# A change to a kernel

A Trainium2 kernel in raw Bass. Each change is traced through the code before it is run; then its result is given, and at the end why.

## The inputs

From the reference program:

~~~python
D_MODEL = 1024
BATCH = 1
SEQ = 256
DEPTH = 1
GRID_W = 64
CTX_LEN = 256
N_MIXERS = 2
CONV_WIDTH = 3
GLA_HEADS = 4
GLA_DK_TOT = D_MODEL // 2
GLA_DV_TOT = D_MODEL
GLA_DK = GLA_DK_TOT // GLA_HEADS
GLA_DV = GLA_DV_TOT // GLA_HEADS
GLA_GATE_RANK = 16
GLA_TAU = 16.0
GLA_CHUNK = 64
D_FF = -(-8 * D_MODEL // (3 * 256)) * 256
N_ADA = 6
EPS = 1e-6
DEPTH_2 = 2
D_FF_2 = 2816
N_NORMS = 6
HEAD_DIM = 64
CONV_CH = 512
CONV_K = 31
SWA_HQ = 8
SWA_HKV = 2
SWA_G = SWA_HQ // SWA_HKV
WINDOW = 128
BLK = 128
FOX_H = 16
AB_IN = 2 * CONV_CH + SWA_HQ * HEAD_DIM + 2 * SWA_HKV * HEAD_DIM
AB_OUT = CONV_CH + SWA_HQ * HEAD_DIM
FOX_IN = 3 * FOX_H * HEAD_DIM + FOX_H
FOX_OUT = FOX_H * HEAD_DIM
NEG = -1e30
_drawn_inputs = setup_inputs
def setup_inputs(seed=0):
    out = dict(first_inputs(seed))
    for name, value in second_inputs(seed + 1).items():
        if name != "x":
            out[name + "_2"] = value
    return out
def setup_inputs(seed=0):
    import zlib
    import numpy as np
    out = dict(_drawn_inputs(seed))
    spreads = {}
    factors = {'norm1_g': 3.016, 'norm2_g': 6.493, 'conv_ln_b_2': 2.976}
    for name, (base, spread) in spreads.items():
        noise = np.random.default_rng([zlib.crc32(name.encode()), seed]).standard_normal(out[name].shape)
        drawn = base * np.exp(spread * noise) if base else spread * noise
        out[name] = __import__('jax').numpy.asarray(drawn.astype(out[name].dtype))
    for name, factor in factors.items():
        out[name] = (out[name] * factor).astype(out[name].dtype)
    return out
~~~

## The kernel

This version passes the check below. Parts that the changes do not touch are left out, as marked.

~~~python
from contextlib import ExitStack
import concourse.bass as bass
from concourse import mybir
ALU = mybir.AluOpType
ACT = mybir.ActivationFunctionType
F32 = mybir.dt.float32
F32R = mybir.dt.float32r
AX_X = mybir.AxisListType.X
P = 128
SEQ = 256
TOKT = SEQ // P
D = 1024
KT = D // P
EPS = 1e-6
NEG = -1e30
SLOT = 2048
NSLOT = 3
# ... lines 18 to 32 left out
CONV, FFN0, FFN1, AB, FFN2, FFN3, FOX, FFN4 = range(8)
UNITS = {CONV: 16, AB: 11, FOX: 16}
BASE = {}
_n = 0
for _s in range(8):
    BASE[_s] = _n
    _n += UNITS.get(_s, FFN_UNITS)
TOTAL = _n
C_CONVW, C_CB, C_LNG, C_LNB, C_PRE = 0, 24, 28, 32, 36
# ... lines 42 to 46 left out
HALF = D // 2
QUARTER = D // 4
# ... lines 49 to 53 left out
NORMED = (CONV, FFN0, AB, FOX)
FOLDED = (FFN1, FFN2, FFN3, FFN4)
# ... lines 56 to 58 left out
def xn_count(s, t):
    return 2 * NORMED.index(s) + t + 1
# ... lines 61 to 63 left out
STAT_Y = 18
# ... lines 65 to 67 left out
LATE = [BASE[s] + 1 for s in range(FFN0, FFN4 + 1)]
def gain_column(n):
    for i, s in enumerate(FOLDED):
        o = n - BASE[s]
# ... lines 72 to 75 left out
def block_program(nc, out, **w):
# ... lines 77 to 85 left out
    def ffn_weights(s):
# ... lines 87 to 90 left out
        layer, half = {FFN1: (0, 0), FFN2: (0, 1), FFN3: (1, 0), FFN4: (1, 1)}[s]
# ... lines 92 to 94 left out
    def norm_row(layer, i):
        return w["norm_g_2"][layer, i:i + 1, :].to_broadcast([P, D])
    PRE_ROW = {FFN1: (0, 0), AB: (0, 2), FFN2: (0, 4), FFN3: (1, 0), FOX: (1, 2), FFN4: (1, 4)}
    POST_ROW = {FFN1: (0, 1), AB: (0, 3), FFN2: (0, 5), FFN3: (1, 1), FOX: (1, 3), FFN4: (1, 5)}
    with ExitStack() as ctx:
        def sb(name, shape, dt=F32):
            return ctx.enter_context(nc.sbuf_tensor(name, shape, dt))
        def sem(name):
            return ctx.enter_context(nc.semaphore(name))
        ps = ctx.enter_context(nc.psum_tensor("ps", [P, 8, 512], F32))
        raw = sb("raw", [P, NSLOT, SLOT])
        w_hi = sb("w_hi", [P, NSLOT, SLOT], F32R)
        w_lo = sb("w_lo", [P, NSLOT, SLOT], F32R)
        x = sb("x_sb", [P, TOKT, D])
        tmp = sb("tmp", [P, TOKT, D])
        xn = sb("xn", [P, TOKT, D])
        xT_hi = sb("xT_hi", [P, KT, SEQ], F32R)
        xT_lo = sb("xT_lo", [P, KT, SEQ], F32R)
        yT_hi = sb("yT_hi", [P, KT, SEQ], F32R)
        yT_lo = sb("yT_lo", [P, KT, SEQ], F32R)
        act_pair = sb("act_pair", [P, 2 * TOKT, FCH])
        sil = act_pair[:, 0:TOKT, :]
        hid = act_pair[:, TOKT:2 * TOKT, :]
        hT_hi = sb("hT_hi", [P, 2, SEQ], F32R)
        hT_lo = sb("hT_lo", [P, 2, SEQ], F32R)
        rows = sb("rows", [P, 4, D])
        ident = sb("ident", [P, P])
        ones = sb("ones", [P, P])
        upper = sb("upper", [P, P])
        par_rows = sb("par_rows", [P, 2, P])
        par = sb("par", [P, N_PAR])
        cw31 = sb("cw31", [P, P])
        mask32 = sb("mask32", [P, 32])
        cond = sb("cond", [P, KT])
        eps = sb("eps", [P, 1])
        warm = sb("warm", [P, 28])
        mod = sb("mod", [P, 2, KT])
        stat = sb("stat", [P, 3, 32])
        sinks = sb("sinks", [P, SWA_HQ])
        soft = sb("soft", [P, 8, 64])
        zf = sb("zf", [P, 8, 2 * FOX_H])
        zf_raw = sb("zf_raw", [P, KT, FOX_H])
        cT = sb("cT", [P, SEQ])
        arena = sb("arena", [P, 11776])
        def part(at, *shape):
            n = 1
            for k in shape:
                n *= k
            assert at + n <= 11776
# ... lines 144 to 149 left out
        rows_flat = rows[:, :, :].rearrange("p r d -> p (r d)")
        quarter_raw = [[part(4096 * q + 2048 * a, 4, 2, QUARTER) for a in range(2)] for q in range(2)]
        quarter_raw.append([rows_flat[:, 2048 * a:2048 * a + 2048].rearrange("p (k s c) -> p k s c", k=4, s=2) for a in range(2)])
        quarter_raw.append([b[:, :, :].rearrange("p t (u s c) -> p (t u) s c", u=2, s=2) for b in (tmp, xn)])
        ada_v_raw = part(0, 2, 2, D)
        ada_p_raw = [part(4096, 2, D), xn[:, :, :]]
        ada_acc = part(6144, D)
        mod_raw = [ada_v_raw[:, 0, :, :], ada_v_raw[:, 1, :, :], rows[:, 2:4, :], tmp[:, :, :]]
        half_sum = act_pair[:, 0:TOKT, :].rearrange("p t c -> p (t c)")
        scale2_sum = act_pair[:, TOKT:2 * TOKT, :].rearrange("p t c -> p (t c)")
        cond_rows = part(11296, P)[0:KT, :]
        cond32 = part(11424, KT, 32)
        sel = part(11680, 3)
        gate_c = part(7168, CCT, SEQ)
        u_pad = part(8192, CCT, SEQ // GRID_W, GRID_W + 2)
        conv_acc = part(9248, CCT, SEQ)
        conv_y = part(10272, CCT, SEQ)
        xnT = part(9248, KT, SEQ)
        alibi = part(0, SWA_HQ, 384)
        rep = part(3072, 4, CCT, REP_W)
        sig = part(7616, TOKT, CONV_CH)
        acc31 = part(7616, CCT, SEQ)
        p_ab = part(8640, 2, 2, 384)
        pT_ab = part(10176, 2, 2, 384)
        ln_y = part(8640, TOKT, CONV_CH)
        ab_y = part(10176, CCT, SEQ)
        ab_rows = rows[:, 2:4, :].rearrange("p a d -> p (a d)")
# ... lines 177 to 181 left out
        tap_w = [b[:, :, :].rearrange("p t d -> p (t d)").rearrange("p (m g c) -> p m g c", m=TAPM // 2, g=CG)
                 for b in (xn, tmp)]
        q_fox = part(0, KT, SEQ)
        k_fox = part(2048, KT, SEQ)
        decay = part(4096, FOX_H, 384)
        zf_hi, zf_lo = [v[:, 4:8, :].rearrange("p k c -> p (k c)").rearrange("p (k c) -> p k c", k=KT) for v in (yT_hi, yT_lo)]
        zf_4 = part(7168, 4, SEQ)
        pT_fox = part(10240, 2, 2, 384)
        v_fox = tmp
        p_fox = xn[:, :, :].rearrange("p t d -> p (t d)")[:, 0:1536].rearrange(
            "p (b h s) -> p b h s", b=2, h=2)
        q_of = {AB: q_ab, FOX: q_fox}
        p_of = {AB: p_ab, FOX: p_fox}
        pT_of = {AB: pT_ab, FOX: pT_fox}
# ... lines 196 to 201 stand in the diff
        par_landed = sem("par_landed")
        quarter_landed = [[sem(f"quarter_landed{q}{a}") for a in range(2)] for q in range(4)]
        part_landed = [sem(f"part_landed{i}") for i in range(NSLOT)]
        part_hi = sem("part_hi")
        part_lo = sem("part_lo")
        xnT_first = sem("xnT_first")
        rest_landed = sem("rest_landed")
        half_ps = sem("half_ps")
# ... lines 210 to 228 left out
        ada_p_landed = [sem(f"ada_p_landed{i}") for i in range(2)]
        ada_p_bias = sem("ada_p_bias")
        ada_p_done = sem("ada_p_done")
        ada_ps = sem("ada_ps")
        ada_row_a = sem("ada_row_a")
        ada_row_v = sem("ada_row_v")
        tap_cleared = sem("tap_cleared")
        g2_row_landed = sem("g2_row_landed")
        y_tok0 = sem("y_tok0")
        y_sq = sem("y_sq")
        y_std = sem("y_std")
        y_rstd = sem("y_rstd")
        x_sq = sem("x_sq")
        x_std = sem("x_std")
        x_rstd = sem("x_rstd")
        x_mid = sem("x_mid")
        gained = sem("gained")
        gain_sq = sem("gain_sq")
        both_sq = sem("both_sq")
        gain_ok = sem("gain_ok")
        t_done = sem("t_done")
        x_new = sem("x_new")
# ... lines 251 to 309 left out
        def slot_of(n):
            return n % NSLOT
        def weight_count(n):
            return n + 1
# ... lines 314 to 317 left out
        def y_unit(b):
            return BASE[b] + UNITS.get(b, FFN_UNITS) - 1
        first_item = {AB: 0, FOX: 4}
        out_kt = {AB: 4, FOX: 0}
# ... lines 322 to 329 left out
        def ffn_index(s):
            return (FFN0, FFN1, FFN2, FFN3, FFN4).index(s)
        block = ctx.enter_context(nc.Block())
        @block.sync
        def _(sp):
            def load(n, j, dst_src):
# ... lines 336 to 338 left out
                for dst, src in dst_src:
                    sp.dma_start(dst, src).then_inc(landed[slot_of(n)], 16)
            def columns(n, wd, k0, c0, width, kts=4):
                dst = raw[:, slot_of(n), 0:kts * width].rearrange("p (k c) -> p k c", k=kts)
                h = kts // 2
                return [(dst[:, i:i + h, :], wd[:, k0 + i:k0 + i + h, c0:c0 + width]) for i in (0, h)]
            def pair_rows(n, wd, k):
                dst = raw[:, slot_of(n), :].rearrange("p (k c) -> p k c", k=2)
                return [(dst[:, i:i + 1, :], wd[:, bass.ds(k + i, 1), :]) for i in range(2)]
            def up_unit(n, gate, up, k0, c0):
                dst = raw[:, slot_of(n), :].rearrange("p (k h c) -> p k h c", k=4, h=2)
                return [(dst[:, :, i, :], wd[:, k0:k0 + 4, bass.ds(c0, FCH)]) for i, wd in enumerate((gate, up))]
            def load_rows(s):
# ... lines 352 to 354 left out
                post = w["final_g"].rearrange("(a d) -> a d", a=1).to_broadcast([P, D]) if s == FFN0 \
                    else norm_row(*POST_ROW[s])
                sp.dma_start(rows[:, 1, :], post).then_inc(rows_landed, 16)
                if s + 1 in NORMED:
                    sp.dma_start(rows[:, 0, :], norm_row(*PRE_ROW[s + 1])).then_inc(rows_landed, 16)
# ... lines 360 to 377 left out
            def load_mod(q):
# ... lines 379 to 383 left out
                sp.dma_start(mod_raw[q % 4], ada_w[:, k:k + 2, section * D:(section + 1) * D]).then_inc(mod_landed[q % 4], 16)
# ... lines 385 to 392 left out
            def load_part(i, a):
# ... lines 394 to 397 left out
                sp.dma_start(dst, src).then_inc((landed if a else part_landed)[slot_of(n + i)], 16)
# ... lines 399 to 422 left out
            sp.dma_start(rows[:, 0, :], w["norm2_g"].to_broadcast([P, D])).then_inc(g2_row_landed, 16)
# ... lines 424 to 435 left out
            sp.dma_start(zf_raw[:, :, :], fox_in[:, :, 3 * D:3 * D + FOX_H]).then_inc(misc_landed, 16)
# ... lines 437 to 484 left out
        def _(pe):
# ... lines 486 to 525 left out
            def first_units(s, banks):
# ... lines 527 to 537 left out
                fresh_lo(s, n, 0, 1, banks[1]).then_inc(w_used, 1)
            def second_unit(s, bank):
                fresh_hi(s, BASE[s] + 1, 1, 1, bank)
                fresh_lo(s, BASE[s] + 1, 1, 1, bank).then_inc(w_used, 1)
# ... lines 542 to 561 left out
            def ffn(s):
# ... lines 563 to 567 left out
                def chunk(n_a, j_hid, j, first):
# ... lines 569 to 571 left out
                    up_part(n_a, 0, 1, j).then_inc(w_used, 1)
                    turn_hid(s, j_hid)
                    up_part(n_a + 1, 4, 0, j).then_inc(up_tok0, 1)
                    up_part(n_a + 1, 4, 1, j).then_inc(w_used, 1)
                    pe.wait_ge(hT_ok, NCH * f + j_hid + 1)
                    down_part(n_a + 2, hT_hi, hT_lo, 0, 0, first, False, j)
                    down_part(n_a + 2, hT_hi, hT_lo, 0, 1, first, False, j).then_inc(w_used, 1)
# ... lines 579 to 588 left out
                up_part(last - 3, 0, 1).then_inc(w_used, 1)
                turn_hid(s, NCH - 2)
                up_part(last - 2, 4, 0).then_inc(up_tok0, 1)
                up_part(last - 2, 4, 1).then_inc(w_used, 1)
# ... lines 593 to 601 left out
                down_part(last, yT_hi, yT_lo, 0, 0, False, True).then_inc(y_tok0, 1)
                down_part(last - 1, hT_hi, hT_lo, 0, 1, False, False).then_inc(w_used, 1)
# ... lines 604 to 606 left out
                down_part(last, yT_hi, yT_lo, 0, 1, False, True, ks=(1,)).then_inc(w_used, 1)
                if s + 1 in NORMED:
                    keep_warm(WARM_NORMED)
            def channel_ks(i, bank, u, hi, lo, k):
# ... lines 611 to 615 left out
                if k == 3:
                    mm.then_inc(w_used, 1)
# ... lines 618 to 621 left out
            def channel_part(i, k):
# ... lines 623 to 625 left out
                if k == 3:
                    pe.wait_ge(raw_done, weight_count(i))
# ... lines 628 to 667 left out
            def pair_part(n, h, bank):
# ... lines 669 to 674 left out
                if h == 1:
                    mm.then_inc(w_used, 1)
# ... lines 677 to 774 left out
            for i, tk in ((0, 0), (0, 1), (1, 0), (1, 1), (2, 0), (3, 0), (2, 1), (3, 1)):
                pe.wait_ge(yT_ok, i // 2 + 1)
                mm = down_part(n + 12 + i, yT_hi, yT_lo, 2 * i, tk, i == 0, i == 3)
                if tk:
                    mm.then_inc(w_used, 1)
                elif i == 3:
                    mm.then_inc(y_tok0, 1)
# ... lines 782 to 795 left out
            token_part(n + 2, 0, 7, 1).then_inc(w_used, 1)
# ... lines 797 to 802 left out
            token_part(n + 3, 1, 7, 1).then_inc(w_used, 1)
# ... lines 804 to 811 left out
            mm.then_inc(w_used, 1)
# ... lines 813 to 868 left out
            down_part(n + 7, yT_hi, yT_lo, 4, 1, True, False).then_inc(w_used, 1)
            down_part(n + 8, yT_hi, yT_lo, 6, 1, False, False).then_inc(w_used, 1)
            pe.wait_ge(yT_ok, 3)
            down_part(n + 9, yT_hi, yT_lo, 0, 0, False, False)
            down_part(n + 10, yT_hi, yT_lo, 2, 0, False, True).then_inc(y_tok0, 1)
            down_part(n + 9, yT_hi, yT_lo, 0, 1, False, False).then_inc(w_used, 1)
            down_part(n + 10, yT_hi, yT_lo, 2, 1, False, True, ks=(0,))
            turn_x(FFN2, 0)
            down_part(n + 10, yT_hi, yT_lo, 2, 1, False, True, ks=(1,)).then_inc(w_used, 1)
            ffn(FFN2)
            ffn(FFN3)
            n = BASE[FOX]
            def value_part(u, t):
                mm = token_part(n + u, u % 2, 4 + 2 * (u // 2) + t, t)
                if t == 1:
                    mm.then_inc(w_used, 1)
# ... lines 885 to 888 left out
            def distance_rows(quad):
# ... lines 890 to 892 left out
                for i in (2 * quad, 2 * quad + 1):
                    for g in range(2):
                        h = 2 * i + g
                        r = slice(32 * (h % 4), 32 * (h % 4) + FOX_H)
# ... lines 897 to 899 left out
            first_units(FOX, (4, 5))
            pe.wait_ge(xT_ok, 4 * FOX + 4)
# ... lines 902 to 923 left out
            def out_part(u, t, ks=(0, 1)):
# ... lines 925 to 928 left out
                if t == 1:
                    mm.then_inc(w_used, 1)
                elif u == 15:
                    mm.then_inc(y_tok0, 1)
# ... lines 933 to 938 left out
            for i in range(FOX_H // 2):
                if i:
                    turn_probs(FOX, i - 1)
                pe.wait_ge(evac_a, EVAC_AB + 2 + 2 * (i // 2 + 1))
                scores(FOX, i)
                half(2 * i + 1)
                if i:
                    head_outputs(FOX, i - 1)
                half(2 * i + 2)
            turn_probs(FOX, 7)
            out_part(14, 1, ks=(0,))
            head_outputs(FOX, 7)
# ... lines 951 to 958 left out
        def _(act):
# ... lines 960 to 964 left out
            def split(n, j=0, wait_used=True):
                v = weight_count(n) - 1
                if n >= TOTAL:
                    return
                act.wait_ge(landed[slot_of(n)], landed_count(n) + 32 * j if isinstance(j, int) else j * 32 + landed_count(n))
                if not (isinstance(j, int) and v + NSLOT * j < NSLOT):
                    act.wait_ge(w_used, v - NSLOT + 1 + NSLOT * j)
                g = gain_column(n)
                if g is None:
                    act.activation(w_hi[:, slot_of(n), :], raw[:, slot_of(n), :], ACT.Copy).then_inc(hi_ready, 1)
                else:
                    for k in range(4):
                        c = slice(k * 512, (k + 1) * 512)
                        a = act.activation(w_hi[:, slot_of(n), c], raw[:, slot_of(n), c], ACT.Copy, scale=par[:, g + k:g + k + 1])
                    a.then_inc(hi_ready, 1)
            def quarter(n, k):
                if k == 0:
                    act.wait_ge(landed[slot_of(n)], landed_count(n))
                    act.wait_ge(w_used, weight_count(n) - NSLOT)
                g = gain_column(n)
                c = slice(k * 512, (k + 1) * 512)
                act.activation(w_hi[:, slot_of(n), c], raw[:, slot_of(n), c], ACT.Copy,
                               scale=1.0 if g is None else par[:, g + k:g + k + 1]).then_inc(hi_ready if k == 3 else hi_piece, 1)
            def square_root(c, src, junk, sq, std, count, less=0):
                act.activation(junk, src, ACT.Square, scale=D ** -0.5, accum_out=stat[:, 0, c:c + 1]).then_inc(sq, 1)
                act.wait_ge(sq, count - less)
                act.activation(stat[:, 1, c:c + 1], stat[:, 0, c:c + 1], ACT.Sqrt, bias=eps[:, 0:1]).then_inc(std, 1)
            def root_y(b, t):
                act.wait_ge(w_used if t else y_tok0, weight_count(y_unit(b)) if t else b + 1)
                e = 2 * (b - FFN1) + t
                square_root(STAT_Y + e, ps[:, 4 + 2 * t:6 + 2 * t, :].rearrange("p b n -> p (b n)"), xn[:, t, :],
                            y_sq, y_std, e + 1)
            def root_x(e, t):
                square_root(2 * e + t, x[:, t, :], (tmp if e else xn)[:, t, :], x_sq, x_std, 2 * e + t + 1, 2 if e > FINAL_EVENT else 0)
            def turned_hi(s, t):
                for h in range(2):
                    act.wait_ge(xT_ps, 4 * s + 2 * t + h + 1)
                    if s == FFN0:
                        for k in range(4):
                            a = act.activation(xT_hi[:, 4 * h + k, t * P:(t + 1) * P], ps[:, turn_bank(s, t, h), k * P:(k + 1) * P],
                                               ACT.Identity, bias=mod[:, 0, 4 * h + k:4 * h + k + 1])
                    else:
                        a = act.activation(xT_hi[:, 4 * h:4 * h + 4, t * P:(t + 1) * P],
                                           ps[:, turn_bank(s, t, h), :].rearrange("p (k c) -> p k c", k=4), ACT.Copy)
                    a.then_inc(xT_hi_ok, 1)
            def between(b, func=None):
                s = b + 1
                def before(t):
                    act.wait_ge(x_new, x_count(b, t, 1))
                    root_x(x_event(s), t)
# ... lines 1015 to 1017 left out
                def summed_square(t):
                    c = 2 * FINAL_EVENT + t
                    act.wait_ge(x_mid, 2 * t + 2)
                    act.activation(tmp[:, t, :], x[:, t, :], ACT.Square, scale=D ** -0.5,
                                   accum_out=stat[:, 0, c:c + 1]).then_inc(x_sq, 1)
                def gained_square(t):
# ... lines 1024 to 1026 left out
                    act.activation(tmp[:, t, :], xn[:, t, :], ACT.Square, scale=D ** -0.5,
                                   accum_out=stat[:, 0, c:c + 1]).then_inc(gain_sq, 1)
                n = BASE[s] + 1 if s < 8 else None
                if b == CONV:
                    act.wait_ge(ada_row_a, 2)
                    before(0)
                    for k in range(4):
                        quarter(n, k)
                    turned_hi(s, 0)
                    before(1)
                    split(n + 1)
# ... lines 1038 to 1046 stand in the diff
                    before(1)
                    split(n + 1)
                    turned_hi(s, 1)
                elif s in FOLDED:
                    if b > FFN0:
                        after(0)
                    for k in range(2):
                        quarter(n, k)
                    turned_hi(s, 0)
                    for k in (2, 3):
                        quarter(n, k)
                    if b > FFN0:
                        after(1)
                        before(0)
                        split(n + 1)
                        turned_hi(s, 1)
                        before(1)
                    else:
# ... lines 1065 to 1072 left out
                        act.activation(stat[:, 1, f:f + 2], stat[:, 0, f:f + 2], ACT.Sqrt, bias=eps[:, 0:1]).then_inc(x_std, 2)
                        act.wait_ge(both_sq, 1)
                        act.activation(stat[:, 1, c:c + 2], stat[:, 2, c:c + 2], ACT.Sqrt).then_inc(x_std, 2)
# ... lines 1076 to 1078 left out
                if func is not None:
                    warm_up(func)
            def ffn(s):
                f, n = ffn_index(s), BASE[s]
                v = weight_count(n)
                def gates(j):
                    for t in range(TOKT):
                        if t == 0:
                            act.wait_ge(up_tok0, NCH * f + 1 + j)
                        else:
                            act.wait_ge(w_used, v + 1 if isinstance(j, int) and j == 0 else v + 3 * j)
                        c = 2 * x_event(s) + t
                        act.activation(sil[:, t, :], ps[:, t, 0:FCH], ACT.Silu,
                                       scale=stat[:, 2, c:c + 1] if s in FOLDED else 1.0).then_inc(sil_done, 1)
# ... lines 1093 to 1109 left out
                def gate_row(h):
                    act.wait_ge(ada_ps, 4 + h)
                    act.activation(rows[:, 2, h * 512:(h + 1) * 512], ps[:, 3, :], ACT.Copy).then_inc(ada_row_a, 1)
# ... lines 1113 to 1118 left out
                warm_up(ACT.Sqrt)
# ... lines 1120 to 1123 left out
            act.dma_start(par_rows[C_B1:C_B1 + 16, 0, :], w["ada_b"][:, 0:2 * D].rearrange("l (r q) -> (l r) q", q=P)).then_inc(par_landed, 16)
# ... lines 1125 to 1128 left out
            warm_up(ACT.Sqrt)
# ... lines 1130 to 1140 left out
            n = BASE[CONV]
# ... lines 1142 to 1144 left out
            def split_part(i, a):
                act.wait_ge((landed if a else part_landed)[slot_of(i)], 16 * (i // NSLOT + 1))
                if i >= NSLOT and a == 0:
                    act.wait_ge(w_used, weight_count(i) - NSLOT)
                c = slice(1024 * a, 1024 * a + 1024)
                act.activation(w_hi[:, slot_of(i), c], raw[:, slot_of(i), c], ACT.Copy).then_inc(hi_ready if a else part_hi, 1)
            def modulated_hi(b):
                act.wait_ge(mod_ok, b + 1)
                for k in (2 * b, 2 * b + 1):
                    a = act.activation(xT_hi[:, k, :], xnT[:, k, :], ACT.Identity, scale=mod[:, 1, k:k + 1], bias=mod[:, 0, k:k + 1])
# ... lines 1155 to 1177 left out
            def gate_out(h):
                act.wait_ge(w_used, weight_count(n + (7 if h else 3)))
# ... lines 1180 to 1183 left out
            def middle_taps(h):
                act.wait_ge(evac_v, 3 if h else 1)
                for c in range(CCT):
                    wt = C_CONVW + KT + 4 * h + c
                    act.activation(conv_acc[:, c, :].rearrange("p (r c) -> p r c", r=4), u_pad[:, c, :, 1:1 + GRID_W], ACT.Copy,
                                   scale=par[:, wt:wt + 1]).then_inc(tap_first, 1)
# ... lines 1190 to 1210 left out
            act.activation(rows[:, 1, :], ps[:, 0:2, :].rearrange("p b n -> p (b n)"), ACT.Copy).then_inc(ada_row_a, 1)
# ... lines 1212 to 1241 left out
            def conv_out(c):
                act.wait_ge(conv_pe, 2 * (c // 2) + 2)
                act.activation(acc31[:, c, :], ps[:, 6 + c // 2, (c % 2) * SEQ:(c % 2 + 1) * SEQ], ACT.Identity,
                               bias=par[:, C_CB + c:C_CB + c + 1]).then_inc(conv_done, 1)
            def queries_out(u):
                act.wait_ge(w_used, weight_count(n + u))
# ... lines 1248 to 1251 left out
            act.wait_ge(w_used, weight_count(n + 1))
# ... lines 1253 to 1260 left out
            act.wait_ge(w_used, weight_count(n + 4))
# ... lines 1262 to 1288 left out
            warm_up(ACT.Sqrt)
            for t in range(TOKT):
                act.wait_ge(ln_stat, t + 1)
                act.activation(zf[:, 7, 8 * t + 2:8 * t + 3], zf[:, 7, 8 * t + 1:8 * t + 2], ACT.Sqrt, bias=eps[:, 0:1]).then_inc(ln_std, 1)
# ... lines 1293 to 1297 left out
            for c in range(CCT):
                a = act.activation(ab_y[:, c, :], ps[:, 6 + c // 2, (c % 2) * SEQ:(c % 2 + 1) * SEQ], ACT.Silu,
                                   scale=par[:, C_LNG + c:C_LNG + c + 1], bias=par[:, C_LNB + c:C_LNB + c + 1])
# ... lines 1301 to 1303 left out
            warm_up(ACT.Sqrt)
# ... lines 1305 to 1311 left out
            n = BASE[FOX]
            act.wait_ge(zf_p, 1)
            act.activation(zf_4[:, 0, :], ps[:, 0, 0:SEQ], ACT.Identity, bias=par[:, C_BF:C_BF + 1]).then_inc(zf_a, 1)
# ... lines 1315 to 1317 left out
            act.activation(zf_4[:, 2, :], zf_4[:, 2, :], ACT.Ln, bias=1.0).then_inc(zf_e, 1)
            def distances(i):
                act.wait_ge(d_ps, i + 1)
                for g in range(2):
                    h = 2 * i + g
                    src = ps[:, g, 0:SEQ]
                    act.activation(decay[:, h, 0:P], src[:, 0:P], ACT.Identity, bias=zf[:, 6, h:h + 1])
                    a = act.activation(decay[:, h, P:3 * P], src, ACT.Identity, bias=zf[:, 6, 16 + h:17 + h])
                a.then_inc(d_raw_a, 1)
            def values_out(h):
                act.wait_ge(w_used, weight_count(n + 2 * h + 1))
                act.activation(v_fox[:, :, h * 512:(h + 1) * 512], ps[:, 4 + 2 * h:6 + 2 * h, :], ACT.Copy).then_inc(evac_a, 1)
            def heads_out(u):
                act.wait_ge(w_used, weight_count(n + u))
# ... lines 1332 to 1339 left out
            act.activation(zf[:, 6, :], ps[:, 0, SEQ:SEQ + 2 * FOX_H], ACT.Copy, scale=-1.0).then_inc(zf_a, 1)
# ... lines 1341 to 1349 left out
            for i in range(FOX_H // 2):
                if i < 7:
                    heads_out(5 + i)
                if i:
                    probs_out(FOX, i - 1)
                split(n + 8 + i)
                exps(FOX, i)
                if i:
                    outputs_hi(FOX, i - 1)
            warm_up(ACT.Sqrt)
            probs_out(FOX, 7)
            split(n + 16)
            outputs_hi(FOX, 7)
            between(FOX, ACT.Silu)
# ... lines 1364 to 1366 left out
        def _(dve):
# ... lines 1368 to 1372 left out
            def split(n, j=0):
                if n >= TOTAL:
                    return
                dve.wait_ge(hi_ready, weight_count(n) + NSLOT * j)
                g = gain_column(n)
                if g is None:
                    dve.tensor_tensor(w_lo[:, slot_of(n), :], raw[:, slot_of(n), :], w_hi[:, slot_of(n), :].bitcast(F32),
                                      ALU.subtract).then_inc(raw_done, 1)
                else:
                    for k in range(4):
                        c = slice(k * 512, (k + 1) * 512)
# ... lines 1384 to 1390 stand in the diff
                for k in pieces:
                    if k == 3:
                        dve.wait_ge(hi_ready, weight_count(n))
# ... lines 1394 to 1399 stand in the diff
                    else:
                        o = dve.scalar_tensor_tensor(lo, v, par[:, g + k:g + k + 1], hi, ALU.mult, ALU.subtract)
                    if k == 3:
                        o.then_inc(raw_done, 1)
            def reciprocal_root(c, std, rstd, count):
                dve.wait_ge(std, count)
                dve.reciprocal(stat[:, 2, c:c + 1], stat[:, 1, c:c + 1]).then_inc(rstd, 1)
                dve.wait_ge(rstd, count)
                return stat[:, 2, c:c + 1]
            def rms_x(e, t):
                return reciprocal_root(2 * e + t, x_std, x_rstd, 2 * e + t + 1)
            def output(t):
                return ps[:, 4 + 2 * t:6 + 2 * t, :].rearrange("p b n -> p (b n)")
# ... lines 1413 to 1427 stand in the diff
                    o = dve.scalar_tensor_tensor(x[:, t, c], tmp[:, t, c], scale, x[:, t, c], ALU.mult, ALU.add)
                    o.then_inc(x_mid if b == FFN0 else x_new, 1)
            def joined_roots():
                c, f = 2 * x_event(FFN1), 2 * FINAL_EVENT
                dve.wait_ge(x_sq, f + 2)
                dve.wait_ge(gain_sq, 2)
                link(dve.tensor_scalar(stat[:, 1, c:c + 2], stat[:, 0, f:f + 2], EPS, EPS * EPS, ALU.mult, ALU.add))
                dve.tensor_tensor(stat[:, 2, c:c + 2], stat[:, 1, c:c + 2], stat[:, 0, c:c + 2], ALU.add).then_inc(both_sq, 1)
                dve.wait_ge(x_std, f + 2)
                dve.reciprocal(stat[:, 2, f:f + 2], stat[:, 1, f:f + 2]).then_inc(x_rstd, 2)
                dve.wait_ge(x_std, c + 2)
                dve.reciprocal(stat[:, 2, c:c + 2], stat[:, 1, c:c + 2]).then_inc(x_rstd, 2)
            def final_x(t):
                f = 2 * FINAL_EVENT + t
                for h in range(2):
                    c = slice(h * 512, (h + 1) * 512)
                    dve.tensor_scalar(x[:, t, c], xn[:, t, c], stat[:, 2, f:f + 1], None, ALU.mult).then_inc(x_new, 1)
            def norm_x(s, t):
                r = rms_x(x_event(s), t)
                dve.scalar_tensor_tensor(xn[:, t, :], x[:, t, :], r, rows[:, 0, :], ALU.mult, ALU.mult).then_inc(xn_done, 1)
            def turned_lo(s, t):
                for h in range(2):
                    at = xT_lo[:, 4 * h:4 * h + 4, t * P:(t + 1) * P]
                    dve.wait_ge(xT_hi_ok, 4 * s + 2 * t + h + 1)
                    if s == FFN0:
                        for k in range(4 * h, 4 * h + 4):
                            o = dve.scalar_tensor_tensor(xT_lo[:, k, t * P:(t + 1) * P], ps[:, turn_bank(s, t, h), (k % 4) * P:(k % 4 + 1) * P],
                                                         mod[:, 0, k:k + 1], xT_hi[:, k, t * P:(t + 1) * P].bitcast(F32),
                                                         ALU.add, ALU.subtract)
                        o.then_inc(xT_ok, 1)
                        continue
                    dve.tensor_tensor(at, ps[:, turn_bank(s, t, h), :].rearrange("p (k c) -> p k c", k=4),
                                      xT_hi[:, 4 * h:4 * h + 4, t * P:(t + 1) * P].bitcast(F32), ALU.subtract).then_inc(xT_ok, 1)
            def between(b):
                s = b + 1
                if b > CONV:
                    dve.wait_ge(rows_landed, rows_count(b))
                n = BASE[s] + 1 if s < 8 else None
                residual(b, 0)
                if b == CONV:
                    norm_x(s, 0)
                    residual(b, 1)
                    turned_lo(s, 0)
                    split_piece(n, (0, 1, 2, 3))
# ... lines 1472 to 1482 stand in the diff
                    split_piece(n, (0, 1))
                    turned_lo(s, 0)
                    split_piece(n, (2, 3))
                    residual(b, 1)
                    turned_lo(s, 1)
                    split(n + 1)
                    joined_roots()
                elif s in FOLDED:
                    split_piece(n, (0, 1))
                    turned_lo(s, 0)
                    split_piece(n, (2, 3))
# ... lines 1494 to 1501 left out
            def gate_weights():
# ... lines 1503 to 1505 left out
                dve.tensor_tensor(zf_lo.rearrange("p k (o h) -> p k o h", o=8), zf_8,
                                  zf_hi.bitcast(F32).rearrange("p k (o h) -> p k o h", o=8), ALU.subtract).then_inc(zf_ok, 1)
            def ffn(s):
                f, n = ffn_index(s), BASE[s]
                def hidden(j):
                    for t in range(TOKT):
                        dve.wait_ge(sil_done, 2 * NCH * f + t + 1 + 2 * j)
                        up = ps[:, t, FCH:2 * FCH]
                        if s in FOLDED:
                            c = 2 * x_event(s) + t
                            o = dve.scalar_tensor_tensor(hid[:, t, :], up, stat[:, 2, c:c + 1], sil[:, t, :], ALU.mult, ALU.mult)
                        else:
                            o = dve.tensor_tensor(hid[:, t, :], up, sil[:, t, :], ALU.mult)
                        o.then_inc(hid_done, 1)
                def turned(j, dst, hi):
                    dve.wait_ge(hT_hi_ok, NCH * f + 1 + j)
                    dve.tensor_tensor(dst, ps[:, 2, :].rearrange("p (f c) -> p f c", f=2), hi.bitcast(F32),
                                      ALU.subtract).then_inc(hT_ok, 1)
# ... lines 1524 to 1531 left out
                if s == FFN1:
# ... lines 1533 to 1542 left out
            n = BASE[CONV]
            for t in range(TOKT):
                dve.tensor_scalar(xn[:, t, :], x[:, t, :], rms_x(0, t), None, ALU.mult).then_inc(xn_done, 1)
            def modulation(q):
                dve.wait_ge(mod_ps, q + 1)
                c = slice(2 * q, 2 * q + 2)
                sums = ps[:, 1 if q else 5, 0:4].rearrange("p (s c) -> p s c", s=2)
                dve.tensor_tensor(mod[:, :, c], sums, par[:, C_B1:C_B1 + 16].rearrange("p (s c) -> p s c", s=2)[:, :, c],
                                  ALU.add).then_inc(mod_mid, 1)
                dve.wait_ge(mod_mid, q + 1)
                dve.scalar_tensor_tensor(mod[:, 1, c], mod[:, 1, c], 1.0, par[:, C_G1 + 2 * q:C_G1 + 2 * q + 2],
                                         ALU.add, ALU.mult).then_inc(mod_ok, 1)
                dve.wait_ge(mod_ok, q + 1)
            def modulated_lo(b):
                fresh = soft[:, :, :].rearrange("p a b -> p (a b)").rearrange("p (k c) -> p k c", k=2)
                for i, k in enumerate((2 * b, 2 * b + 1)):
                    o = dve.tensor_scalar(fresh[:, i, :], xnT[:, k, :], mod[:, 1, k:k + 1], mod[:, 0, k:k + 1], ALU.mult, ALU.add)
# ... lines 1560 to 1564 left out
                dve.tensor_tensor(xT_lo[:, 2 * b:2 * b + 2, :], fresh, xT_hi[:, 2 * b:2 * b + 2, :].bitcast(F32),
                                  ALU.subtract).then_inc(xT_ok, 1)
            def split_part(i, a, ks=(0, 1)):
                if a:
                    dve.wait_ge(hi_ready, weight_count(i))
                else:
                    dve.wait_ge(part_hi, weight_count(i))
                for k in ks:
                    c = slice((2 * a + k) * 512, (2 * a + k + 1) * 512)
                    dve.tensor_tensor(w_lo[:, slot_of(i), c], raw[:, slot_of(i), c], w_hi[:, slot_of(i), c].bitcast(F32),
                                      ALU.subtract).then_inc(raw_done if 2 * a + k == 3 else part_lo, 1)
# ... lines 1576 to 1601 left out
            def u_out(h):
                dve.wait_ge(w_used, weight_count(n + (9 if h else 4)))
# ... lines 1604 to 1609 left out
            def outer_taps(h):
                for i, tp in ((0, 0), (1, 2)):
                    for c in range(CCT):
# ... lines 1613 to 1618 left out
                        dve.scalar_tensor_tensor(o, u_pad[:, c, :, tp:tp + GRID_W], par[:, wt:wt + 1], o, ALU.mult, ALU.add).then_inc(tap, 1)
            def conv_out(h):
                dve.wait_ge(w_used, weight_count(n + (11 if h else 5)))
# ... lines 1622 to 1624 left out
                dve.tensor_tensor(conv_y.rearrange("p a b -> p (a b)"), ps[:, 4:6, :].rearrange("p b n -> p (b n)"),
                                  conv_acc.rearrange("p a b -> p (a b)"), ALU.mult).then_inc(evac_v, 1)
            def conv_lo(h):
                dve.wait_ge(yT_hi_ok, h + 1)
                dve.tensor_tensor(yT_lo[:, 4 * h:4 * h + 4, :], conv_y, yT_hi[:, 4 * h:4 * h + 4, :].bitcast(F32),
                                  ALU.subtract).then_inc(yT_ok, 1)
            def section_sum(i, acc):
                dve.wait_ge(sum_bias, 64)
                dve.wait_ge(mod_sum_ps, 4 * i + 4)
                dve.tensor_tensor(acc, ps[:, 0, :], acc, ALU.add).then_inc(mod_sum_sb, 1)
# ... lines 1635 to 1658 left out
            dve.scalar_tensor_tensor(rows[:, 0, :], ps[:, 0:2, :].rearrange("p b n -> p (b n)"), 1.0, rows[:, 0, :],
                                     ALU.add, ALU.mult).then_inc(ada_row_v, 1)
# ... lines 1661 to 1676 left out
            def scaled(s, i, bias, sink=None):
# ... lines 1678 to 1681 left out
                dve.scalar_tensor_tensor(p[:, i % 2, :, :], ps[:, item_bank(i):item_bank(i) + 2, 0:384], DH ** -0.5, bias,
                                         ALU.mult, ALU.add).then_inc(s_sb, 1)
# ... lines 1684 to 1694 left out
                dve.tensor_scalar(soft[:, 1, c:c + 4], soft[:, 0 if sink is None else 4, c:c + 4], -1.0, None,
                                  ALU.mult).then_inc(m_ok, 1)
# ... lines 1697 to 1714 left out
            def outputs_lo(s, i):
                dve.wait_ge(oT_hi_ok, first_item[s] + i + 1)
                dve.tensor_tensor(yT_lo[:, out_kt[s] + i, :], ps[:, item_bank(i), 0:SEQ],
                                  yT_hi[:, out_kt[s] + i, :].bitcast(F32), ALU.subtract).then_inc(oT_ok, 1)
# ... lines 1719 to 1728 left out
            def glu(t):
                dve.tensor_tensor(sig.rearrange("p a b -> p (a b)")[:, t * 512:(t + 1) * 512], ps[:, 6 + t, :],
                                  sig.rearrange("p a b -> p (a b)")[:, t * 512:(t + 1) * 512], ALU.mult).then_inc(evac_v, 1)
# ... lines 1732 to 1737 left out
            dve.wait_ge(w_used, weight_count(n + 3))
# ... lines 1739 to 1770 left out
            for t in range(TOKT):
                dve.tensor_scalar(ln_y[:, t, :], ps[:, 6 + t, :], zf[:, 7, 8 * t:8 * t + 1], zf[:, 7, 8 * t + 3:8 * t + 4],
                                  ALU.subtract, ALU.mult).then_inc(ln_out, 1)
            outputs_lo(AB, 3)
            dve.wait_ge(yT_hi_ok, 3)
            dve.tensor_tensor(yT_lo[:, 0:4, :], ab_y, yT_hi[:, 0:4, :].bitcast(F32), ALU.subtract).then_inc(yT_ok, 1)
# ... lines 1777 to 1785 left out
            dve.scalar_tensor_tensor(zf_4[:, 1, :], zf_4[:, 0, :], -1.0, zf_4[:, 0, :], ALU.mult, ALU.min).then_inc(zf_z, 1)
# ... lines 1787 to 1789 left out
            dve.tensor_tensor_scan(cT[:, :], zf_4[:, 2, :], zf_4[:, 3, :], 0.0, ALU.add, ALU.subtract).then_inc(zf_v, 1)
# ... lines 1791 to 1807 left out
            for i in range(FOX_H // 2):
# ... lines 1809 to 1814 left out
                if i:
                    outputs_lo(FOX, i - 1)
            probs_out(FOX, 7)
            outputs_lo(FOX, 7)
            split(n + 16)
            between(FOX)
# ... lines 1821 to 1823 left out
        def _(pool):
# ... lines 1825 to 1829 left out
            pool.memset(eps[:, :], EPS)
# ... lines 1831 to 1838 left out
            link(pool.tensor_tensor(sel[:, 0:2], ident[:, 0:64:32], ident[:, 64:P:32], ALU.add))
            link(pool.memset(cond32[:, :, :], 0.0))
            pool.tensor_tensor(sel[:, 2:3], sel[:, 0:1], sel[:, 1:2], ALU.add)
# ... lines 1842 to 1854 left out
            def sum_rows(acc, section):
                for h in range(2):
                    pool.dma_start(acc[32 * h:32 * h + 1, :],
                                   w["ada_b"][:, section * D + h * HALF:section * D + (h + 1) * HALF]).then_inc(sum_bias, 16)
# ... lines 1859 to 1865 left out
            def load_ada_p(q):
                c0, k = ADA_P[q // ADA_CH] * D, 2 * (q % ADA_CH)
                pool.dma_start(ada_p_slot(q), ada_w[:, k:k + 2, c0:c0 + D]).then_inc(ada_p_landed[q % 2], 16)
            def ada_p_slot(q):
                return ada_v_raw[:, 1, :, :] if q >= ADA_CH and q % 2 else ada_p_raw[q % 2]
            def ada_p_chunk(q):
                pool.wait_ge(ada_p_landed[q % 2], 16 * (q // 2 + 1))
                for i in range(2):
                    k = 2 * (q % ADA_CH) + i
                    a = ada_p_slot(q)[:, i, :]
                    link(pool.tensor_scalar(a, a, cond[:, k:k + 1], None, ALU.mult))
                    o = pool.tensor_tensor(ada_acc, a, ada_acc, ALU.add)
# ... lines 1878 to 1882 left out
            def ada_p_section(i):
                link(pool.memset(ada_acc, 0.0))
                pool.dma_start(ada_acc[0:1, :], w["ada_b"][:, ADA_P[i] * D:(ADA_P[i] + 1) * D]).then_inc(ada_p_bias, 16)
# ... lines 1886 to 1906 left out
            for t in range(TOKT):
                pool.wait_ge(x_mid, 2 * t + 2)
                pool.tensor_tensor(xn[:, t, :], x[:, t, :], rows[:, 1, :], ALU.mult).then_inc(gained, 1)
            pool.wait_ge(ada_ps, 5)
            pool.wait_ge(x_rstd, 2 * x_event(FFN1) + 2)
# ... lines 1912 to 1918 left out
            for h in range(SWA_HQ):
                slope = 2.0 ** (-8.0 * (h + 1) / SWA_HQ)
                b0, b1 = alibi[:, h, 0:P], alibi[:, h, P:3 * P]
                link(pool.tensor_scalar(alibi[:, h, :], dist, -slope, None, ALU.mult))
                link(pool.affine_select(out=b1, in_=b1, compare_op=ALU.is_ge, fill=NEG, base=P,
                                        pattern=[[-1, 2 * P]], channel_multiplier=1))
                pool.affine_select(out=b0, in_=b0, compare_op=ALU.is_ge, fill=NEG, base=0,
                                   pattern=[[-1, P]], channel_multiplier=1)
# ... lines 1927 to 1932 stand in the diff
            for h in range(2):
                o = pool.tensor_tensor(tap_w[h].rearrange("p m g c -> p (m g) c"),
# ... lines 1935 to 1940 stand in the diff
                    d = decay[:, h, :].rearrange("p (k s) -> p k s", k=3)[:, 0::2, :]
                    a = pool.affine_select(out=d, in_=d, compare_op=ALU.is_ge, fill=NEG, base=0,
                                           pattern=[[0, 2], [-1, P]], channel_multiplier=1)
                a.then_inc(d_ok, 1)
_INS = ["x", "c", "ada_w", "ada_b", "norm1_g", "norm2_g", "conv_w_in", "conv_w", "conv_w_out", "ffn_w_in", "ffn_w_out",
        "final_g", "norm_g_2", "ffn_w_gate_2", "ffn_w_up_2", "ffn_w_down_2", "ab_w_in_2", "conv_w_2", "conv_b_2",
        "conv_ln_g_2", "conv_ln_b_2", "swa_sinks_2", "ab_w_out_2", "fox_w_in_2", "fox_b_f_2", "fox_w_out_2"]
def kernel(**inputs):
# ... lines 1949 to 1957 left out
    out = nc.dram_tensor("out", (1, SEQ, D), F32, kind="ExternalOutput").ap()
# ... lines 1959 to 1961 left out
~~~

## The check

Each version is built for the chip and then run in the instruction-level simulator with its race detector on. The run must end, and the outputs must be finite and agree with the reference within bounds. A version can fail by a data race, a semaphore race, a deadlock, NaN or inf, wrong values, a read of memory that it has not written, or a refusal by the build. The simulator fills memory that was never written with NaN and refuses most reads of bytes that still belong to an earlier tile.

## Change 1, to the kernel above

~~~diff
--- before.py
+++ after.py
@@ -196,6 +196,7 @@
         landed = [sem(f"landed{i}") for i in range(NSLOT)]
         hi_ready = sem("hi_ready")
         hi_piece = sem("hi_piece")
+        step_lo = sem("step_lo")
         raw_done = sem("raw_done")
         w_used = sem("w_used")
         x_landed = [sem(f"x_landed{i}") for i in range(TOKT)]
@@ -1038,9 +1039,10 @@
                     turned_hi(s, 1)
                 elif s in NORMED:
                     after(0)
-                    for k in range(3):
+                    quarter(n, 0)
+                    before(0)
+                    for k in (1, 2):
                         quarter(n, k)
-                    before(0)
                     after(1)
                     turned_hi(s, 0)
                     quarter(n, 3)
@@ -1384,7 +1386,7 @@
                         o = dve.scalar_tensor_tensor(w_lo[:, slot_of(n), c], raw[:, slot_of(n), c], par[:, g + k:g + k + 1],
                                                      w_hi[:, slot_of(n), c].bitcast(F32), ALU.mult, ALU.subtract)
                     o.then_inc(raw_done, 1)
-            def split_piece(n, pieces):
+            def split_piece(n, pieces, other=None):
                 if n >= TOTAL:
                     return
                 g = gain_column(n)
@@ -1394,6 +1396,8 @@
                     else:
                         dve.wait_ge(hi_piece, 3 * LATE.index(n) + k + 1)
                     c = slice(k * 512, (k + 1) * 512)
+                    if k == 3 and other is not None:
+                        dve.wait_ge(step_lo, other)
                     lo, v, hi = w_lo[:, slot_of(n), c], raw[:, slot_of(n), c], w_hi[:, slot_of(n), c].bitcast(F32)
                     if g is None:
                         o = dve.tensor_tensor(lo, v, hi, ALU.subtract)
@@ -1413,15 +1417,14 @@
             def residual(b, t):
                 if b == FFN0:
                     dve.wait_ge(ada_row_a, 4)
+                dve.wait_ge(w_used if t else y_tok0, weight_count(y_unit(b)) if t else b + 1)
+                scale = 1.0
                 if b <= FFN0:
-                    dve.wait_ge(w_used if t else y_tok0, weight_count(y_unit(b)) if t else b + 1)
                     dve.tensor_tensor(tmp[:, t, :], output(t), rows[:, 2 if b else 1, :], ALU.mult).then_inc(t_done, 1)
-                    scale = 1.0
                 else:
-                    e = 2 * (b - FFN1) + t
-                    r = reciprocal_root(STAT_Y + e, y_std, y_rstd, e + 1)
-                    dve.scalar_tensor_tensor(tmp[:, t, :], output(t), r, rows[:, 1, :], ALU.mult, ALU.mult).then_inc(t_done, 1)
-                    scale = 1.0 if b in (AB, FOX) else 0.5
+                    part = 1.0 if b in (AB, FOX) else 0.5
+                    dve.scalar_tensor_tensor(tmp[:, t, :], output(t), part, rows[:, 1, :], ALU.mult, ALU.mult).then_inc(t_done, 1)
+                    scale = reciprocal_root(STAT_Y + 2 * (b - FFN1) + t, y_std, y_rstd, 2 * (b - FFN1) + t + 1)
                 dve.wait_ge(t_done, 2 * b + t + 1)
                 for h in range(2):
                     c = slice(h * 512, (h + 1) * 512)
@@ -1472,11 +1475,11 @@
                     norm_x(s, 1)
                     turned_lo(s, 1)
                 elif s in NORMED:
-                    split_piece(n, (0, 1, 2))
+                    split_piece(n, (0,))
                     norm_x(s, 0)
                     residual(b, 1)
                     turned_lo(s, 0)
-                    split_piece(n, (3,))
+                    split_piece(n, (3,), other=2 if s == AB else 4)
                     norm_x(s, 1)
                     turned_lo(s, 1)
                 elif b == FFN0:
@@ -1927,6 +1930,14 @@
                 a = pool.affine_select(out=b1, in_=b1, compare_op=ALU.is_ge, fill=NEG, base=-1,
                                        pattern=[[1, 2 * P]], channel_multiplier=-1)
             a.then_inc(bias_built, 1)
+            def late_pieces(s):
+                n = BASE[s] + 1
+                for k in (1, 2):
+                    c = slice(k * 512, (k + 1) * 512)
+                    pool.wait_ge(hi_piece, 3 * LATE.index(n) + k + 1)
+                    pool.tensor_tensor(w_lo[:, slot_of(n), c], raw[:, slot_of(n), c], w_hi[:, slot_of(n), c].bitcast(F32),
+                                       ALU.subtract).then_inc(step_lo, 1)
+            late_pieces(AB)
             pool.wait_ge(xT_ok, 4 * AB + 4)
             pool.wait_ge(raw_done, weight_count(BASE[AB] + 6))
             cw = cw31[:, :].rearrange("p (m g) -> p m g", m=TAPM)
@@ -1935,6 +1946,7 @@
                                        cw[:, 4 * h:4 * h + 4, :].rearrange("p m (g o) -> p (m g) o", o=1).to_broadcast([P, 4 * CG, 32]),
                                        mask32[:, :].rearrange("p (o c) -> p o c", o=1).to_broadcast([P, 4 * CG, 32]), ALU.mult)
             o.then_inc(tap_w_ok, 1)
+            late_pieces(FOX)
             for i in range(FOX_H // 2):
                 pool.wait_ge(d_raw_v if i % 2 else d_raw_a, i // 2 + 1)
                 for h in (2 * i, 2 * i + 1):
~~~

### Trace

1. The diff, in order.
 - A semaphore `step_lo` is added.
 - ACT `between`, `NORMED` branch: the order becomes after(0), quarter 0, before(0), quarters 1 and 2, after(1). It touches `w_hi`, `hi_piece`, `x_std`, and the junk rows of `tmp`.
 - DVE `split_piece` gets `other`, a wait on `step_lo` before piece 3.
 - DVE `residual`: for b > FFN0 the PSUM read of `output(t)` (banks 4+2t and 5+2t) now follows a wait on `y_tok0` or `w_used`. The reciprocal root moves after it and becomes the scalar of the update of `x`.
 - DVE `between`, `NORMED`: only piece 0 and piece 3 stay, with `other` 2 or 4.
 - Pool: `late_pieces(AB)` and `late_pieces(FOX)` write pieces 1 and 2 of `w_lo`, two `step_lo` increments each.

2. Stage numbers: CONV 0, FFN0 1, FFN1 2, AB 3, FFN2 4, FFN3 5, FOX 6, FFN4 7. `NORMED` after CONV means s = AB (b = FFN1) and s = FOX (b = FFN3). `LATE` runs from FFN0, so AB has index 2 and FOX index 5. Pool waits `hi_piece` >= 8 and 9 for AB, then 17 and 18 for FOX. `quarter` gives three `hi_piece` increments per late unit, so AB's pieces 0, 1, 2 bring 7, 8, 9. The counts agree.

3. Are the slot's bytes free when Pool writes `w_lo`? `quarter(n, 0)` waits for `landed` and for `w_used` >= weight_count(n) - 3, which covers the previous unit of that slot. Quarters 1 and 2 follow on ACT, a strict FIFO, and each raises `hi_piece` on its own completion. Pool's waits on 8 and 9 therefore cover the landing of `raw`, the release of `w_lo`, and the `w_hi` piece it reads. The operands are all SBUF, which GpSimd may access.

4. Can `raw` be refilled, or `w_lo` be used, before Pool ends? The increment of `raw_done` sits on piece 3, and `dve.wait_ge(step_lo, other)` stands before that instruction. Two increments come from AB, two more from FOX, all from Pool; the values 2 and 4 need all of them. A consumer that waits on `raw_done` is thus behind Pool's writes. No other printed line raises `step_lo`, so no foreign increment meets these waits. Pool and DVE write disjoint 512-column ranges.

5. Could these waits form a cycle? DVE, AB entry: residual(b, 0) needs `y_std` from after(0), first on ACT; then piece 0 needs quarter 0; norm_x(0) needs before(0), which needs `x_new` from residual(b, 0). ACT then does quarters 1 and 2 without any wait on DVE and goes to after(1). DVE's residual(b, 1) needs that root. turned_lo(0) needs turned_hi(0), which needs PE's turn of `xn`. Piece 3 needs quarter 3 and Pool. Pool before `late_pieces(AB)` waits on FFN1-entry events and builds `alibi`; before `late_pieces(FOX)` it needs AB's `xT_ok` and `raw_done`, both earlier. No cycle shows in the printed lines.

6. The `tmp` rows: residual(b, 0) writes `tmp[:, 0, :]`, then updates `x` behind `t_done`. before(0) writes junk to the same row, but only after `x_new`. Residual of FOX overwrites `v_fox` (= `tmp`); `y_tok0` is raised by a later PE matmul than the `head_outputs` calls, and matmuls complete in program order. That is ordered. The AB taps in `tap_w[1]` (also `tmp`) are covered the same way where they are PE reads; the taps' matmuls themselves are left out.

7. The arithmetic of `residual`: before, tmp = output·r·row and x += scale·tmp. Now tmp = output·part·row and x += r·tmp, with part 1.0 or 0.5. These agree up to rounding. The root is a [P, 1] fp32 pointer scalar, legal on VectorE, and `reciprocal_root` waits on `rstd` before returning it, so it is not read stale.

8. What did the removed order hold? Formerly `r = reciprocal_root(STAT_Y + e, y_std, y_rstd, e + 1)` stood before the DVE read of `output(t)`. `y_std` is raised by the Sqrt that comes after the Square waited for by `act.wait_ge(sq, count - less)`. So ACT's Square had ended reading PSUM before DVE began reading it. Now DVE begins after `y_tok0` >= b + 1 or `w_used` >= weight_count(y_unit(b)).

9. What does ACT wait for? `root_y` has `act.wait_ge(w_used if t else y_tok0, weight_count(y_unit(b)) if t else b + 1)`, literally the same condition, and then its Square reads `ps[:, 4 + 2 * t:6 + 2 * t, :]`. First trip, b = FFN1, t = 0: both engines wait `y_tok0` >= 3, then ACT reads banks 4 and 5 on 128 partitions while DVE reads banks 4 and 5 on the same partitions. For t = 1 both can be in banks 6 and 7. The call of `root_y` inside `after` is left out, but its definition takes exactly these operands, and `y_std`, which DVE waits on, comes from it.

10. Is there a line that separates the two reads? DVE's wait on `y_std` is now after its PSUM read. ACT has no printed wait for `t_done` inside `root_y`. With t = 0 both are released by one PE increment, so overlap is the expected schedule. Does read against read matter? The Trainium skill's PSUM page says that two engines on one bank and quadrant in the same cycle raise `PSUM_COLLISION`, ScalarE read with VectorE read included, with colliding reads returning wrong data. So this is a bank conflict, not a harmless shared read.

11. A second consequence: `t_done` used to imply that ACT's Square was finished; now it can fire while that Square still reads. Whether PE uses `t_done` to free banks 4 to 7 is in left-out lines, so nothing is rested on it.

12. Weighing: Pool's pieces are closed by the `hi_piece` and `step_lo` waits, and no deadlock shows. The conflict of step 9 is met first at b = FFN1, t = 0, and recurs at every later residual. The forecast is a failure as an unordered simultaneous access of ACT and DVE to one PSUM bank; the remaining doubt is whether the checker reports read against read.

Verdict before the run: it fails with a data race (chance of passing: 14 in 100).

### Result

The version failed with a data race.

~~~text
PsumBankConflict: PSUM bank conflict (core 0): Activation READ(ps) and the earlier DVE READ(ps) both use PSUM bank 4, partitions 0-31, and nothing orders them: the earlier instruction is DVE instruction #344 and engine Activation is only synchronized with DVE instructions through #342.
Prior Instruction I-6438 : DVE TensorScalarPtr wait:S[y_tok0]>=3 out=[dt.float32@tmp_set:[[2048, 128], [1, 1024]]] in=[dt.float32@ps_set+2048:[[4096, 128], [1, 1024]], 0.5, dt.float32@rows_set+1024:[[4096, 128], [1, 1024]]] op0=AluOpType.mult reverse0=False op1=AluOpType.mult reverse1=False apply_transpose=False is_tensor_scalar_addr=False is_scalar_tensor_tensor=True is_tensor_tensor_scan=False negate_second_output=False  update:S[t_done]++1
Current Instruction I-5335 : ACT Activation wait:S[y_tok0]>=3 out=[dt.float32@xn_set:[[2048, 128], [1, 1024]], dt.float32@stat_set+18:[[96, 128], [1, 1]]] in=[dt.float32@ps_set+2048:[[4096, 128], [1, 1024]], 0, 0.03125, 0] func=ActivationFunctionType.Square  update:S[y_sq]++1
~~~

## Trying a fix

Step 9 found this fault: at `y_tok0` >= 3 (b = FFN1, t = 0), DVE #344's product and ACT's Square both read bank 4. A repair must order DVE after Square at both `t`; `y_sq` does so and keeps the product ahead of the root.

~~~diff
--- before.py
+++ after.py
@@ -1418,5 +1418,8 @@
                 if b == FFN0:
                     dve.wait_ge(ada_row_a, 4)
-                dve.wait_ge(w_used if t else y_tok0, weight_count(y_unit(b)) if t else b + 1)
+                if b <= FFN0:
+                    dve.wait_ge(w_used if t else y_tok0, weight_count(y_unit(b)) if t else b + 1)
+                else:
+                    dve.wait_ge(y_sq, 2 * (b - FFN1) + t + 1)
                 scale = 1.0
                 if b <= FFN0:
~~~

`y_sq` reaches e + 1 only when the Square for that b and t is complete, and that Square itself waited for PE, so DVE follows both. `t_done` again implies that Square has ended. Later increments come from ACT in order, and `after(0)` needs nothing from this residual, so no count or cycle goes wrong. The remaining risk is a hidden fault in the `late_pieces` on Pool or the reordered quarters, whose counts held in steps 2 to 5. Chance of passing: 86 in 100.

The patched version passed the check.

The run confirms that waiting for `y_sq` orders the two reads, and it shows no second fault; the patched version was not run on a chip. The patch cures the fault and gives up only the overlap of DVE's product with the Square. "A repair must order DVE after Square" is too strong: Square after DVE's `t_done` would also be an order. That `after(0)` needs nothing from this residual rests on left-out lines.

## Why change 1 failed

The deciding rule is in the Trainium skill's PSUM page: two engines on one bank and quadrant must be ordered, a ScalarE read against a VectorE read included.

Before the change the `y_std` wait protected DVE's read, because the Sqrt that raises `y_std` follows ACT's wait on the Square's `y_sq`.

A run on the chip would go wrong if the reads overlap: that page reports `PSUM_COLLISION` and mostly wrong read data for this pairing.

The trace in hindsight. Steps 8 to 10 decided it, and they hold: the removed `y_std` order, the wait shared by both engines, and the read-against-read rule.

The first result settles the doubt in step 12: the checker does report two reads. It stopped at the first pair, so step 12's recurrence at later residuals and the t = 1 pair of step 9 were not shown by a message. The calls of `root_y` in `after`, and part of step 6's ordering of `tmp`, rested on left-out lines.

The loss in step 11, `t_done` no longer implying that the Square ended, is closed in the patched version: the wait on `y_sq` stands before the instruction that raises `t_done`.

To carry over. When a change moves a PSUM read ahead of a wait it used to follow, list what that wait ordered besides its data. On trn2 a ScalarE read and a VectorE read of one bank and quadrant still need an order.
